# A change to a kernel

A Trainium2 kernel in raw Bass. Each change is traced through the code before it is run; then its result is given, and at the end why.

## The inputs

From the reference program:

~~~python
D_MODEL = 1024
BATCH = 1
SEQ = 256
DEPTH = 2
HEAD_DIM = 64
N_HEADS_A = 8
N_HEADS_B = 8
D_ATTN = (N_HEADS_A + N_HEADS_B) * HEAD_DIM
D_ATTN_IN = 3 * D_ATTN + N_HEADS_B
MOBA_BLOCK = 256
MOBA_TOPK = 3
MOBA_QCHUNK = 32
FOX_QBLOCK = 128
REL_BUCKETS = 32
REL_MAX_DIST = 128
SGU_CHUNK = 128
SGU_GROUPS = 8
SGU_WIDTH = D_MODEL
D_FF = 2816
PLE_DIM = 256
N_EVEN = (DEPTH + 1) // 2
N_ODD = DEPTH // 2
DN_ALPHA = (2.0 * DEPTH) ** 0.25
DN_BETA = (8.0 * DEPTH) ** -0.25
LN_EPS = 1e-5
NEG_INF = -1e30
kernel_name = "hybrid_moba_fox_gmlp_macaron_deepnorm"
_drawn_inputs = setup_inputs
def setup_inputs(seed: int = 0) -> dict:
    key = jax.random.key(seed)
    ks = jax.random.split(key, 20)
    D = D_MODEL
    def nrm(k, shape, s):
        return jax.random.normal(k, shape, jnp.float32) * s
    return {
        "x": nrm(ks[0], (BATCH, SEQ, D), 1.0),
        "p": nrm(ks[1], (DEPTH, BATCH, SEQ, PLE_DIM), 1.0),
        "ln_g": 1.0 + nrm(ks[2], (DEPTH, 3, D), 0.02),
        "ln_b": nrm(ks[3], (DEPTH, 3, D), 0.02),
        "ffn_w_gate": nrm(ks[4], (DEPTH, 2, D, D_FF), D ** -0.5),
        "ffn_w_up": nrm(ks[5], (DEPTH, 2, D, D_FF), D ** -0.5),
        "ffn_w_down": nrm(ks[6], (DEPTH, 2, D_FF, D), DN_BETA * D_FF ** -0.5),
        "attn_w_in": nrm(ks[7], (N_EVEN, D, D_ATTN_IN), D ** -0.5),
        "attn_b_f": jax.random.uniform(ks[8], (N_EVEN, N_HEADS_B), jnp.float32, 2.0, 6.0),
        "attn_w_out": nrm(ks[9], (N_EVEN, D_ATTN, D), DN_BETA * D_ATTN ** -0.5),
        "rel_bias": nrm(ks[10], (REL_BUCKETS, N_HEADS_A), 0.5),
        "sgu_w_in": nrm(ks[11], (N_ODD, D, 2 * SGU_WIDTH), D ** -0.5),
        "sgu_b_in": nrm(ks[12], (N_ODD, 2 * SGU_WIDTH), 0.02),
        "sgu_ln_g": 1.0 + nrm(ks[13], (N_ODD, SGU_WIDTH), 0.02),
        "sgu_ln_b": nrm(ks[14], (N_ODD, SGU_WIDTH), 0.02),
        "sgu_w_s": nrm(ks[15], (N_ODD, SGU_GROUPS, SGU_CHUNK, SGU_CHUNK), SGU_CHUNK ** -0.5),
        "sgu_b_s": 1.0 + nrm(ks[16], (N_ODD, SGU_GROUPS, SGU_CHUNK), 0.1),
        "sgu_w_out": nrm(ks[17], (N_ODD, SGU_WIDTH, D), DN_BETA * SGU_WIDTH ** -0.5),
        "ple_w_proj": nrm(ks[18], (DEPTH, PLE_DIM, D), PLE_DIM ** -0.5),
        "ple_w_gate": nrm(ks[19], (DEPTH, D, D), D ** -0.5),
    }
def setup_inputs(seed=0):
    import zlib
    import numpy as np
    out = dict(_drawn_inputs(seed))
    spreads = {}
    factors = {'rel_bias': 3.184, 'sgu_b_in': 8.0, 'sgu_ln_g': 8.0, 'sgu_ln_b': 8.0, 'sgu_b_s': 2.843}
    for name, (base, spread) in spreads.items():
        noise = np.random.default_rng([zlib.crc32(name.encode()), seed]).standard_normal(out[name].shape)
        drawn = base * np.exp(spread * noise) if base else spread * noise
        out[name] = __import__('jax').numpy.asarray(drawn.astype(out[name].dtype))
    for name, factor in factors.items():
        out[name] = (out[name] * factor).astype(out[name].dtype)
    return out
~~~

## The kernel

This version passes the check below. Parts that the changes do not touch are left out, as marked.

~~~python
import math
from contextlib import ExitStack
import numpy as np
import concourse.bass as bass
from concourse import mybir
F32 = mybir.dt.float32
F32R = mybir.dt.float32r
ALU = mybir.AluOpType
ACT = mybir.ActivationFunctionType
AXX = mybir.AxisListType.X
P = 128
D = 1024
S = 256
HALVES = S // P
KB = D // P
FF = 2816
FC = 256
NCH = FF // FC
HD = 64
HEADS = 8
PLE = 256
# ... lines 22 to 27 stand in the diff
PHASES = [("ffn", 0, 0), ("attn", 0, 1), ("ffn", 0, 2), ("ple", 0, 0),
          ("ffn", 1, 0), ("sgu", 1, 1), ("ffn", 1, 2), ("ple", 1, 0)]
SGU_ORDER = [2, 3, 0, 1]
PAIR = [(0, 0), (1, 0), (0, 1), (1, 1)]
# ... lines 32 to 39 stand in the diff
    ("head", n) for n in range(15, 2 * 8 + 2)] + [("oT", 1, 0), ("oT", 1, 1)]
def attn_tp_uses():
    uses, count = {}, [0, 0]
    for e in ATTN_ORDER:
        if e[0] in ("turn", "oT"):
# ... lines 45 to 47 left out
        elif e[0] == "head" and e[1] >= 1 and e[1] <= 2 * HEADS:
            banks = [(("probs", e[1] - 1), (e[1] - 1) % 2)]
        else:
            banks = []
        for key, bank in banks:
# ... lines 53 to 62 stand in the diff
    for kind, _, s in PHASES:
        out.append(dict(now))
        now = {k: now[k] + per[kind][k] for k in now}
        if kind == "ffn" and s == 2:
# ... lines 67 to 69 left out
def build(nc, bucket_onehot, x_in, p_in, ln_g, ln_b, w_gate, w_up, w_down, attn_w_in, attn_b_f, attn_w_out,
# ... lines 71 to 75 left out
    for k, (kind, _, _) in enumerate(PHASES):
# ... lines 77 to 80 left out
    with ExitStack() as ctx:
        def sb(name, shape, dt=F32, where=ctx):
            return where.enter_context(nc.sbuf_tensor(name, shape, dt))
        def sem(name):
            return ctx.enter_context(nc.semaphore(name))
# ... lines 86 to 90 left out
        x_tok = sb("x_tok", [P, HALVES, D])
        t_tok = sb("t_tok", [P, HALVES, D])
        xT_hi = sb("xT_hi", [P, KB, S], F32R)
        xT_lo = sb("xT_lo", [P, KB, S], F32R)
# ... lines 95 to 100 stand in the diff
        p_tok = sb("p_tok", [P, HALVES, PLE])
        probs = sb("probs", [P, 2, 384])
        logits = sb("logits", [P, 2, 384])
        probsT = sb("probsT", [P, 2, 384])
        ident = sb("ident", [P, P])
# ... lines 106 to 116 left out
        stats = small[:, 112:136].rearrange("p (h n) -> p h n", h=2)
# ... lines 118 to 131 left out
        with ExitStack() as region:
            u_sgu = sb("u_sgu", [P, HALVES, D], where=region)
            v_sgu = sb("v_sgu", [P, HALVES, D], where=region)
            ws_tok = sb("ws_tok", [P, HEADS, P], where=region)
            ws_T = sb("ws_T", [P, HEADS, P], where=region)
        region_end = sb("region_tail", [P, 2, 2 * D + 2 * D])
# ... lines 138 to 144 stand in the diff
        c_hi = sb("c_hi", [HEADS, S + P], F32R)
        c_lo = sb("c_lo", [HEADS, S + P], F32R)
        sel_r = sb("sel_r", [HEADS, HEADS * P], F32R)
        lf = head_c[:, :].rearrange("p (n s) -> p n s", s=S)
        acc = [ctx.enter_context(nc.psum_tensor(f"acc{h}", [P, 2, 512], F32)) for h in range(2)]
        gu = [ctx.enter_context(nc.psum_tensor(f"gu{h}", [P, 512], F32)) for h in range(2)]
        tp = [ctx.enter_context(nc.psum_tensor(f"tp{h}", [P, 512], F32)) for h in range(2)]
        heads_out = [[acc[1][:, 0, :], acc[1][:, 1, :]], [gu[0][:, :], gu[1][:, :]]]
        raw_a, raw_b, raw_d = sem("raw_a"), sem("raw_b"), sem("raw_d")
        high_a, high_b, high_d = sem("high_a"), sem("high_b"), sem("high_d")
# ... lines 155 to 160 stand in the diff
        tp_hi = [sem("tp_hi0"), sem("tp_hi1")]
        tp_taken = [sem("tp_taken0"), sem("tp_taken1")]
        act_done = sem("act_done")
        tok_ready = sem("tok_ready")
        acc_read = sem("acc_read")
        x_loaded, p_loaded = [sem("x_loaded0"), sem("x_loaded1")], sem("p_loaded")
        ln_loaded = sem("ln_loaded")
        var_ready, rstd_ready = sem("var_ready"), sem("rstd_ready")
        step = sem("step")
        const_ready, pool_step = sem("const_ready"), sem("pool_step")
        bias_in, bias_mm, bias_sb, bias_st, bias_ld, bias_flip, bias_done = (
            sem("bias_in"), sem("bias_mm"), sem("bias_sb"), sem("bias_st"), sem("bias_ld"), sem("bias_flip"),
            sem("bias_done"))
        f_loaded, f_hi, f_split, f_mm, f_exp, f_arg, f_ln, f_cum = (
            sem("f_loaded"), sem("f_hi"), sem("f_split"), sem("f_mm"), sem("f_exp"),
            sem("f_arg"), sem("f_ln"), sem("f_cum"))
        s_full, s_taken, p_ready, pv_done = sem("s_full"), sem("s_taken"), sem("p_ready"), sem("pv_done")
# ... lines 178 to 183 stand in the diff
        def g_source(k, c, part):
            kind, i, s = PHASES[k]
            rows = slice(4 * part, 4 * part + 4)
            if kind == "ffn":
                cols = bass.DynSlice(c * FC, FC)
# ... lines 189 to 200 left out
        def _(sp):
            def load_half(n, k, c, part):
# ... lines 203 to 205 left out
                for b, cols, src in g_source(k, c, part):
                    sp.dma_start(raw[:, b, cols], src).then_inc(loaded, 16)
# ... lines 208 to 251 left out
        def _(pe):
            def product(dst, hi, lo, w_hi, w_lo, first=True, last=True):
                for b in range(len(hi)):
                    pe.matmul(dst, hi[b], w_hi[b], start=first and b == 0, stop=False)
                    pe.matmul(dst, hi[b], w_lo[b], start=False, stop=False)
                    done = pe.matmul(dst, lo[b], w_hi[b], start=False, stop=last and b == len(hi) - 1)
                return done
            def g_piece(slot, h, dst, k_from, k_to):
                tok = slice(h * P, (h + 1) * P)
                ks = range(k_from, k_to)
                return product(dst, [xT_hi[:, b, tok] for b in ks], [xT_lo[:, b, tok] for b in ks],
                               [g_hi[:, slot, b, :] for b in ks], [g_lo[:, slot, b, :] for b in ks],
                               first=k_from == 0, last=k_to == KB)
            def g_product(n, slot, h, dst, operand_wait=None, between=None):
                first = isinstance(n, int) and n == 0 and h == 0
                for part in range(2):
                    if operand_wait is not None:
# ... lines 269 to 274 left out
                    done = g_piece(slot, h, dst, 2 if first and part == 0 else 4 * part, 4 * part + 4)
                    if part == 0 and between is not None:
                        between()
                done.then_inc(g_done, 1)
# ... lines 279 to 293 stand in the diff
                if not (isinstance(use, int) and use == 0):
                    pe.wait_ge(tp_taken[bank], use)
                for q, src in enumerate(srcs):
                    rows = src.shape[0]
                    done = pe.transpose(tp[bank][0:src.shape[1], rows * q:rows * q + rows], src,
                                        ident[0:rows, 0:rows])
                done.then_inc(tp_full[bank], 1)
            def token_transposes(src, h, use, needs):
                for j in range(2):
                    pe.wait_ge(*needs[j])
                    transposes(j, use, [src[:, h, 512 * j + P * q:512 * j + P * q + P] for q in range(4)])
            def xT_wait(h, use):
                for j in range(2):
                    pe.wait_ge(tp_taken[j], use[h] + 1)
# ... lines 308 to 313 stand in the diff
                token_transposes(x_tok, 1, 1, [(x_loaded[1], 16)] * 2)
            for k, (kind, i, s) in enumerate(PHASES):
                B = bases[k]
                g0, d0, u0, t0, x0, a0 = (B[q] for q in ("g", "d", "u", "t", "x", "a"))
                if kind == "ffn":
# ... lines 319 to 337 stand in the diff
                        up(0, 0, 0, between=half1)
                    else:
                        up(0, 0, 0)
                        half1()
                    xT_wait(1, use)
                    up(0, 0, 1)
                    if k == 0:
# ... lines 345 to 376 stand in the diff
                    for n, (j, h) in enumerate(PAIR):
                        if n < 2:
                            bank_free(j, u0)
# ... lines 380 to 383 left out
                        if n == 3 and k + 1 < len(PHASES):
                            ln_turn(0, x0, (t0, t0 + 1))
# ... lines 386 to 394 stand in the diff
                if kind == "attn":
                    def scores(n):
                        g, hh, sl = n // HEADS, n % HEADS, n % 2
                        rows, blk = slice(HD * (hh % 2), HD * (hh % 2) + HD), 4 * g + hh // 2
                        if n == 0:
                            pe.wait_ge(f_arg, 1)
                        if hh == 0:
                            for b in range(2):
# ... lines 403 to 408 stand in the diff
                                          start=start, stop=False)
                        for i_q, cols in ((1, slice(0, S)), (0, slice(S, S + P))):
                            done = pe.matmul(acc[0][:, sl, cols], qT[rows, blk, i_q * P:i_q * P + P],
                                             kT[rows, blk, 0:cols.stop - cols.start], start=g == 0,
                                             stop=g == 0 or i_q == 0)
                        done.then_inc(s_full, 1)
                    def probs_turn(n):
                        pe.wait_ge(p_ready, n + 1)
                        bank, at = tp_of[("probs", n)]
                        transposes(bank, t0 + at, [probs[:, bank, P * q:P * q + P] for q in range(3)])
                    def values(n):
                        g, hh, sl = n // HEADS, n % HEADS, n % 2
                        pe.wait_ge(tp_taken[sl], t0 + tp_of[("probs", n)][1] + 1)
# ... lines 422 to 432 left out
                    for e in ATTN_ORDER:
# ... lines 434 to 470 left out
                        if e[0] == "oT":
                            j, h = e[1:]
                            pe.wait_ge(tok_ready, x0 + 2 * j + h + 1)
                            transposes(h, t0 + tp_of[e][1],
                                       [t_tok[:, h, 512 * j + P * q:512 * j + P * q + P] for q in range(4)])
                    out0, y_turn = g0 + 6, None
                    after = (t0 + 5 + HEADS + 2, t0 + 5 + HEADS + 3)
                    def y_wait(j, h):
                        pe.wait_ge(tp_taken[h], t0 + tp_of[("oT", j, h)][1] + 1)
                if kind == "sgu":
                    def mix(h):
                        pe.wait_ge(vn_ready, 2 * (h + 1))
                        for g in range(HEADS):
                            done = pe.matmul(acc[h][:, g // 4, P * (g % 4):P * (g % 4) + P], ws_T[:, g, :],
# ... lines 485 to 491 stand in the diff
                        bank_free(n % 2, u0 + n // 2)
# ... lines 493 to 511 stand in the diff
                    for n, (j, h) in enumerate(PAIR):
                        if n == 2 and y_turn is not None:
                            y_turn(1)
                        if n == 3:
                            ln_turn(0, x0 + 4, after)
# ... lines 517 to 522 left out
        def _(act):
            def copy(dst, src, scale=1.0):
                return act.activation(dst, src, ACT.Copy, scale=scale)
            def hi_g(n, part):
                raw, loaded, done = ((rawA, raw_a, high_a), (rawB, raw_b, high_b))[part]
                hi_g_into(n, n % 2, part)
            def hi_g_into(n, slot, part):
                raw, loaded, done = ((rawA, raw_a, high_a), (rawB, raw_b, high_b))[part]
                act.wait_ge(loaded, 32 * n + 32)
                if not (isinstance(n, int) and n < 2):
                    act.wait_ge(g_done, g_used(n - 2))
                copy(g_hi[:, slot, 4 * part:4 * part + 4, :], raw[:, :, :]).then_inc(done, 1)
# ... lines 535 to 539 left out
            def xT_high(h, use):
                for j in range(2):
                    xT_high_block(j, h, use + h, bank=j)
            def xT_high_block(j, h, use, bank):
                act.wait_ge(tp_full[bank], use + 1)
                copy(xT_hi[:, 4 * j:4 * j + 4, h * P:(h + 1) * P],
                     tp[bank][:, :].rearrange("p (b t) -> p b t", b=4)).then_inc(tp_hi[bank], 1)
            def hT_high(h, use, at=None):
                act.wait_ge(tp_full[h], use + 1)
                copy(hT_hi[:, h if at is None else at, :, :], tp[h][:, 0:2 * P].rearrange("p (b t) -> p b t", b=2)).then_inc(tp_hi[h], 1)
            xT_high(0, 0)
            act.wait_ge(raw_q, 32)
            copy(g_hi[:, 0, 0:2, :], rawA[:, 0:2, :]).then_inc(high_q, 1)
            act.wait_ge(raw_a, 32)
            copy(g_hi[:, 0, 2:4, :], rawA[:, 2:4, :]).then_inc(high_a, 1)
# ... lines 555 to 557 left out
            for k, (kind, i, s) in enumerate(PHASES):
                B = bases[k]
                g0, d0, u0, t0, x0, a0 = (B[q] for q in ("g", "d", "u", "t", "x", "a"))
                last_phase = k + 1 == len(PHASES)
                if kind == "ffn":
                    def gate(c, h, value=None):
                        act.wait_ge(g_done, 2 * c + (2 * g0 + h + 1))
                        act.activation(stage[:, h, 0:FC], gu[h][:, 0:FC], ACT.Silu).then_inc(act_done, 1)
                    def chunk(c, cs):
                        slot = (g0 + cs + 1) % 2
                        if k == 0 and cs == 0:
                            half1()
                        hi_g_into(c + (g0 + 1), slot, 0)
                        if k > 0 and cs == 0:
# ... lines 572 to 584 stand in the diff
                    c = NCH - 1
# ... lines 586 to 602 stand in the diff
                    def half1(use=use):
                        xT_high(1, use)
                if kind == "ple":
# ... lines 606 to 608 left out
                    for n, (j, h) in enumerate(PAIR):
                        if n == 2:
                            half1()
                        act.wait_ge(g_done, 2 * g0 + n + 1)
                        if n >= 2:
                            act.wait_ge(tok_ready, x0 + n - 1)
                        act.activation(stage[:, j, :], gu[j][:, :], ACT.Sigmoid).then_inc(act_done, 1)
# ... lines 616 to 621 left out
                if kind == "attn":
                    for e in ATTN_ORDER:
                        if e[0] == "g":
                            c, h = e[1:]
                            hi_g(g0 + c + 1, h)
                            act.wait_ge(g_done, 2 * (g0 + c) + h + 1)
                            if c % 3 == 2:
                                g = c // 3
                                copy(v_att[:, h, 512 * g:512 * g + 512], gu[h][:, :]).then_inc(gu_taken[h], 1)
                            else:
                                if c > 0:
                                    before = {1: 0, 3: 1, 4: 3}[c]
                                    act.wait_ge(tp_full[h], t0 + tp_of[("turn", before, h)][1] + 1)
                                copy(stage[:, h, :], gu[h][:, :], SCALE if c % 3 == 0 else 1.0)\
                                    .then_inc(gu_taken[h], 1)
# ... lines 637 to 644 stand in the diff
                            act.wait_ge(f_arg, 2)
                            act.activation(lf[:, 5, :], lf[:, 4, :], ACT.Ln).then_inc(f_ln, 1)
                        elif e[0] == "head":
                            n = e[1]
                            if n < 2 * HEADS:
                                b = n % 2
                                act.wait_ge(s_taken, n + 1)
                                for q, cols in ((0, slice(0, S)), (1, slice(S, S + P))):
                                    done = act.activation(probs[:, b, cols], logits[:, b, cols], ACT.Exp,
                                                          bias=neg_max[:, b, q:q + 1],
                                                          accum_out=row_sum[:, 1 - q, n:n + 1])
                                done.then_inc(p_ready, 1)
                            if 1 <= n <= 2 * HEADS:
                                b, at = tp_of[("probs", n - 1)]
                                act.wait_ge(tp_full[b], t0 + at + 1)
                                if n >= 3:
                                    act.wait_ge(pv_done, n - 2)
                                copy(probsT[:, b, :], tp[b][:, 0:384]).then_inc(tp_taken[b], 1)
# ... lines 663 to 668 left out
                    after, end = g0 + 8, t0 + 5 + HEADS + 2
                if kind == "sgu":
                    def gelu(n, dst, cols):
                        act.wait_ge(gu_taken[n % 2], u0 + n // 2 + 1)
                        act.activation(dst[:, cols[0], 512 * cols[1]:512 * cols[1] + 512], stage[:, n % 2, :],
                                       ACT.Gelu_apprx_tanh).then_inc(act_done, 1)
                    hi_g(g0 + 1, 0)
                    half1()
# ... lines 677 to 686 stand in the diff
                    hi_g(g0 + 3, 0)
                    gelu(3, v_sgu, (1, 1))
                    hi_g(g0 + 3, 1)
                    gelu(4, u_sgu, (0, 0))
                    gelu(5, u_sgu, (0, 1))
# ... lines 692 to 703 stand in the diff
                    hi_g(after, 1)
                    def half1(use=end):
                        xT_high(1, use)
        @block.vector
        def _(dve):
# ... lines 709 to 713 left out
            def low(dst, src, hi):
                return dve.tensor_tensor(dst, src, hi.bitcast(F32), ALU.subtract)
            def lo_g_into(n, slot, part):
                raw, high, done = ((rawA, high_a, split_a), (rawB, high_b, split_b))[part]
                ks = slice(4 * part, 4 * part + 4)
                dve.wait_ge(high, n + 1)
                low(g_lo[:, slot, ks, :], raw[:, :, :], g_hi[:, slot, ks, :]).then_inc(done, 1)
            def lo_g(n, part):
                lo_g_into(n, n % 2, part)
            def lo_d(m, slot):
                dve.wait_ge(high_d, m + 1)
                low(d_lo[:, slot, :, :], rawD[:, :, :], d_hi[:, slot, :, :]).then_inc(split_d, 1)
            def xT_low(h, use):
                for j in range(2):
                    xT_low_block(j, h, use + h, bank=j)
            def xT_low_block(j, h, use, bank):
                dve.wait_ge(tp_hi[bank], use + 1)
                part = (slice(None), slice(4 * j, 4 * j + 4), slice(h * P, (h + 1) * P))
                low(xT_lo[part], tp[bank][:, :].rearrange("p (b t) -> p b t", b=4), xT_hi[part])\
                    .then_inc(tp_taken[bank], 1)
            def hT_low(h, use, at=None):
                at = h if at is None else at
# ... lines 736 to 748 stand in the diff
                cols = slice(512 * j, 512 * j + 512)
                link(dve.scalar_tensor_tensor(out=src[:, cols], in0=src[:, cols], scalar=mean_var[:, h, 0:1],
                                              in1=gamma[:, cols], op0=ALU.subtract, op1=ALU.mult))
                if j == 0:
# ... lines 753 to 774 stand in the diff
            dve.wait_ge(high_a, 1)
            low(g_lo[:, 0, 2:4, :], rawA[:, 2:4, :], g_hi[:, 0, 2:4, :]).then_inc(split_a, 1)
            lo_g(0, 1)
            light = True
            half1_steps = (lambda: xT_low(1, 0),)
            def half1():
                for part in half1_steps:
# ... lines 782 to 787 stand in the diff
                    def gated(c, h):
                        dve.wait_ge(act_done, 2 * c + (a0 + h + 1))
                        dve.scalar_tensor_tensor(out=stage[:, h, FC:2 * FC], in0=stage[:, h, 0:FC], scalar=0.5,
                                                 in1=gu[h][:, FC:2 * FC], op0=ALU.mult, op1=ALU.mult)\
                            .then_inc(gu_taken[h], 1)
                    def chunk(c, cs):
                        slot = (g0 + cs + 1) % 2
# ... lines 795 to 799 left out
                        lo_g_into(c + (g0 + 1), slot, 0)
                        if cs == 0 and light:
                            if k > 0:
                                half1()
# ... lines 804 to 820 stand in the diff
                    c = NCH - 1
# ... lines 822 to 841 stand in the diff
                    light = False
# ... lines 843 to 850 stand in the diff
                    low_1()
                    for n, (j, h) in enumerate(PAIR):
                        cols = slice(512 * j, 512 * j + 512)
                        if n == 2 and not last_phase:
                            lo_g(g0 + 2, 0)
                        if n % 2 == 0:
                            dve.wait_ge(d_done, 2 * d0 + h + 1)
# ... lines 858 to 861 left out
                        dve.tensor_tensor(x_tok[:, h, cols], x_tok[:, h, cols], stage[:, j, :], ALU.add)\
                            .then_inc(tok_ready, 1)
# ... lines 864 to 868 left out
                if kind == "attn":
                    def group_out(g):
                        dve.wait_ge(pv_done, HEADS * (g + 1))
                        cols = slice(HEADS * g, HEADS * g + HEADS)
# ... lines 873 to 968 left out
                if kind == "sgu":
# ... lines 970 to 1015 left out
                    for part in range(2):
                        lo_g(g0 + 5, part)
# ... lines 1018 to 1026 stand in the diff
                    light = False
                    half1_steps = norm_half1(r0, ln0, (g_done, 2 * out0 + 4), end)
        @block.gpsimd
        def _(pool):
            pool.memset(ident[:, :], 0.0).then_inc(pool_step, 1)
            pool.wait_ge(pool_step, 1)
            pool.affine_select(out=ident[:, :], in_=ident[:, :], compare_op=ALU.not_equal, fill=1.0, base=0,
                               pattern=[[-1, P]], channel_multiplier=1).then_inc(const_ready, 1)
            pool.memset(flip[:, :], 0.0).then_inc(pool_step, 1)
            pool.wait_ge(pool_step, 2)
            pool.affine_select(out=flip[:, :], in_=flip[:, :], compare_op=ALU.not_equal, fill=1.0, base=1 - P,
                               pattern=[[1, P]], channel_multiplier=1).then_inc(const_ready, 1)
            pool.dma_start(rel_sb[:, :], rel_bias).then_inc(bias_in, 16)
            pool.dma_start(onehot_sb, bucket_onehot).then_inc(bias_in, 16)
            pool.memset(neg_half, -0.5).then_inc(pool_step, 1)
            def load_ln(ln):
                g, b = [(ln_g[i, s], ln_b[i, s]) for i, s in ((0, 0), (0, 1), (0, 2), (1, 0))][ln] if ln < 4 \
                    else ((sgu_ln_g[0], sgu_ln_b[0]), (ln_g[1, 1], ln_b[1, 1]), (ln_g[1, 2], ln_b[1, 2]))[ln - 4]
                for dst, src in ((gamma, g), (beta, b)):
                    pool.dma_start(dst[:, :], src.partition_broadcast(P)).then_inc(ln_loaded, 16)
# ... lines 1047 to 1049 left out
                pool.dma_start(wf_raw[:, :, :], attn_w_in[0].rearrange("(b p) n -> p b n", p=P)
                               [:, :, 6 * 512:6 * 512 + HEADS]).then_inc(f_loaded, 16)
                pool.dma_start(bs_col, sgu_b_s[0].rearrange("g t -> t g")).then_inc(rows_loaded, 16)
# ... lines 1053 to 1064 stand in the diff
            pool.wait_ge(bias_st, 16)
            ln_end = []
            for k, (kind, _, _) in enumerate(PHASES):
                if kind == "ffn":
# ... lines 1069 to 1073 left out
            for ln in range(total["ln"]):
                for h in range(HALVES):
                    pool.wait_ge(var_ready, 2 * ln + h + 1)
                    pool.tensor_tensor(rstd[:, h:h + 1], var_eps[:, h:h + 1], neg_half, ALU.pow)\
                        .then_inc(rstd_ready, 1)
                    if ln == 0 and h == 0:
                        pool.wait_ge(d_done, 2 * NCH)
# ... lines 1081 to 1085 left out
                if ln == 3:
# ... lines 1087 to 1089 left out
                    pool.affine_select(out=ws_tok[:, :, :], in_=ws_tok[:, :, :], compare_op=ALU.is_ge, fill=0.0,
                                       base=0, pattern=[[0, HEADS], [-1, P]], channel_multiplier=1)\
# ... lines 1092 to 1124 left out
~~~

## The check

Each version is built for the chip and then run in the instruction-level simulator with its race detector on. The run must end, and the outputs must be finite and agree with the reference within bounds. A version can fail by a data race, a semaphore race, a deadlock, NaN or inf, wrong values, a read of memory that it has not written, or a refusal by the build. The simulator fills memory that was never written with NaN and refuses most reads of bytes that still belong to an earlier tile. The race detector takes semaphore waits and drains, with what follows from them, as order. Queue order serves between TensorE's matmuls and transposes, except in the row-tile case below; on another engine it does not order a compute instruction's write after an earlier compute instruction's read, whatever the distance. It also counts as data races, when nothing orders them, two engines on one PSUM bank and 32-partition quadrant, reads included; two matmuls from different row tiles of one tiling mode into one bank and quadrant; and two Pool instructions in which different Q7 cores both read or both write the same 16 partitions, the cores being counted from each operand's start partition. A wait on an engine's compute instruction covers its earlier compute instructions. Most reads of SBUF or PSUM bytes last written under another tensor's name are refused, padding included.

## Change 1, to the kernel above

~~~diff
--- before.py
+++ after.py
@@ -22,6 +22,7 @@
 DEPTH = 2
 ALPHA = (2.0 * DEPTH) ** 0.25
 EPS = 1e-5
+WARM = 10
 NEG = -1e30
 SCALE = HD ** -0.5
 BUCKETS = 32
@@ -32,8 +33,8 @@
 ATTN_ORDER = [
     ("g", 0, 0), ("half1",), ("flip",), ("g", 0, 1), ("turn", 0, 0), ("forget",),
     ("g", 1, 0), ("turn", 0, 1), ("exp",), ("g", 1, 1), ("turn", 1, 0), ("log",),
-    ("g", 2, 0), ("turn", 1, 1), ("g", 2, 1),
-    ("g", 3, 0), ("head", 0), ("g", 3, 1), ("turn", 3, 0), ("cT",), ("head", 1),
+    ("g", 2, 0), ("turn", 1, 1), ("g", 2, 1), ("cT",),
+    ("g", 3, 0), ("head", 0), ("g", 3, 1), ("turn", 3, 0), ("head", 1),
     ("g", 4, 0), ("turn", 3, 1), ("head", 2), ("g", 4, 1), ("turn", 4, 0), ("head", 3), ("head", 4),
     ("g", 5, 0), ("turn", 4, 1), ("head", 5), ("head", 6), ("g", 5, 1), ("head", 7), ("head", 8),
 ] + [("head", n) for n in range(9, 13)] + [("oT", 0, 0), ("head", 13), ("head", 14), ("oT", 0, 1)] + [
@@ -53,10 +54,12 @@
             uses[key] = (bank, count[bank])
             count[bank] += 1
     return uses
+def p_use(s, c, h):
+    return 1 if s == 2 and c >= 2 - h else 0
 def phase_bases():
     per = {"ffn": dict(g=NCH, d=NCH, u=NCH, t=NCH + 2, v=NCH + 2, a=2 * NCH, x=4, r=4, ln=1),
            "attn": dict(g=8, d=0, u=6, t=5 + HEADS + 2 + 2, v=4, a=0, x=8, r=4, ln=1),
-           "sgu": dict(g=6, d=0, u=4, t=1 + 2 + 2, v=4, a=8, x=8, r=4, ln=2),
+           "sgu": dict(g=6, d=0, u=4, t=2 + 2, v=4, a=8, x=8, r=4, ln=2),
            "ple": dict(g=2, d=1, u=2, t=2, v=2, a=4, x=4, r=0, ln=0)}
     now = dict(g=0, d=0, u=0, t=2, v=2, a=0, x=0, r=0, ln=0)
     out = []
@@ -95,6 +98,8 @@
         stage = sb("stage", [P, HALVES, 512])
         hT_hi = sb("hT_hi", [P, 3, 2, P], F32R)
         hT_lo = sb("hT_lo", [P, 3, 2, P], F32R)
+        pT_hi = sb("pT_hi", [P, HALVES, 2, P], F32R)
+        pT_lo = sb("pT_lo", [P, HALVES, 2, P], F32R)
         gamma = sb("gamma", [P, D])
         beta = sb("beta", [P, D])
         bias_tab = sb("bias_tab", [P, 2048])
@@ -138,7 +143,6 @@
         del region_end
         causal = sb("causal", [P, S])
         causal_c = sb("causal_c", [P, 2, 384])
-        sel = sb("sel", [HEADS, HEADS * P])
         rel_sb = sb("rel_sb", [BUCKETS, HEADS])
         onehot_sb = probs[0:BUCKETS, :, :].rearrange("p a b -> p (a b)")[:, 0:512]
         bias_row_sb = logits[0:HEADS, :, :].rearrange("p a b -> p (a b)")[:, 0:512]
@@ -155,6 +159,7 @@
         raw_q, high_q, split_q = sem("raw_q"), sem("high_q"), sem("split_q")
         split_a, split_b, split_d = sem("split_a"), sem("split_b"), sem("split_d")
         g_done = sem("g_done")
+        d_first = sem("d_first")
         d_done = sem("d_done")
         gu_taken = [sem("gu_taken0"), sem("gu_taken1")]
         tp_full = [sem("tp_full0"), sem("tp_full1")]
@@ -178,6 +183,7 @@
         ws_loaded, vn_ready, mix_done, sgu_bias_ld, ws_raw = (
             sem("ws_loaded"), sem("vn_ready"), sem("mix_done"), sem("sgu_bias_ld"),
             sem("ws_raw"))
+        ws_turned, ws_taken = sem("ws_turned"), sem("ws_taken")
         rows_loaded = sem("rows_loaded")
         out_done = sem("out_done")
         block = ctx.enter_context(nc.Block())
@@ -279,15 +285,16 @@
             def bank_free(bank, uses):
                 if not (isinstance(uses, int) and uses == 0):
                     pe.wait_ge(gu_taken[bank], uses)
-            def d_product(m, slot, h, first, last, js=(0, 1), at=None):
-                at = h if at is None else at
+            def d_product(m, slot, h, hi, lo, first, last, js=(0, 1)):
                 pe.wait_ge(split_d, m + 1)
                 for j in js:
                     cols = slice(512 * j, 512 * j + 512)
-                    done = product(acc[h][:, j, :], [hT_hi[:, at, b, :] for b in range(2)],
-                                   [hT_lo[:, at, b, :] for b in range(2)],
+                    done = product(acc[h][:, j, :], [hi[:, b, :] for b in range(2)],
+                                   [lo[:, b, :] for b in range(2)],
                                    [d_hi[:, slot, b, cols] for b in range(2)],
                                    [d_lo[:, slot, b, cols] for b in range(2)], first=first, last=last)
+                    if j == 0 and last:
+                        done.then_inc(d_first, 1)
                 if 1 in js:
                     done.then_inc(d_done, 1)
             def transposes(bank, use, srcs):
@@ -308,6 +315,8 @@
             def ln_turn(h, x0, use):
                 token_transposes(x_tok, h, use[h], [(tok_ready, x0 + 2 * h + j + 1) for j in range(2)])
             pe.wait_ge(const_ready, 1)
+            for _ in range(WARM):
+                pe.matmul(acc[0][:, 0, 0:P], ident[:, :], ident[:, :], start=True, stop=True)
             use = (0, 1)
             token_transposes(x_tok, 0, 0, [(x_loaded[0], 16)] * 2)
             def half1():
@@ -319,19 +328,22 @@
                     def up(c, cs, h, between=None):
                         bank_free(h, u0 + c)
                         g_product(g0 + c, (g0 + cs) % 2, h, gu[h][:, :], between=between)
-                    def turn(c, h):
+                    def turn(c, cs, h):
                         pe.wait_ge(gu_taken[h], u0 + c + 1)
-                        transposes(h, t0 + c, [stage[:, h, FC + P * b:FC + P * b + P] for b in range(2)])
+                        transposes(h, t0 + c + p_use(s, cs, h), [stage[:, h, FC + P * b:FC + P * b + P] for b in range(2)])
                     def down(c, cs, h, js=(0, 1)):
-                        pe.wait_ge(tp_taken[h], t0 + c + 1)
-                        d_product(d0 + c, (d0 + cs) % 2, h, first=cs == 0, last=cs == NCH - 1, js=js,
-                                  at=2 if h == 1 and cs == NCH - 1 else h)
+                        pe.wait_ge(tp_taken[h], t0 + c + 1 + p_use(s, cs, h))
+                        if k == 0 and cs == 0 and h == 1:
+                            pe.wait_ge(bias_sb, 1)
+                        at = 2 if h == 1 and cs == NCH - 1 else h
+                        d_product(d0 + c, (d0 + cs) % 2, h, hT_hi[:, at], hT_lo[:, at], first=cs == 0,
+                                  last=cs == NCH - 1, js=js)
                     def chunk(c, cs):
                         up(c, cs, 0)
-                        turn(c - 1, 1)
+                        turn(c - 1, cs - 1, 1)
                         down(c - 1, cs - 1, 0)
                         up(c, cs, 1)
-                        turn(c, 0)
+                        turn(c, cs, 0)
                         down(c - 1, cs - 1, 1)
                     xT_wait(0, use)
                     if k == 0 or PHASES[k - 1][0] == "ple":
@@ -345,32 +357,30 @@
                         pe.wait_ge(bias_in, 32)
                         pe.matmul(acc[1][0:HEADS, 1, :], rel_sb[:, :], onehot_sb, start=True,
                                   stop=True).then_inc(bias_mm, 1)
-                    turn(0, 0)
-                    if k == 0:
-                        pe.wait_ge(bias_sb, 1)
+                    turn(0, 0, 0)
                     chunk(1, 1)
+                    if s == 2:
+                        pe.wait_ge(p_loaded, 16 * (i + 1))
+                        for h in range(HALVES):
+                            transposes(h, t0 + 2 - h, [p_tok[:, h, P * b:P * b + P] for b in range(2)])
                     with pe.Fori(0, (NCH - 3) // 2) as r:
                         for e in range(2):
                             chunk(r * 2 + (2 + e), 2 + e)
                     c = NCH - 1
                     up(c, c, 0)
-                    turn(c - 1, 1)
+                    turn(c - 1, c - 1, 1)
                     down(c - 1, c - 1, 0)
-                    turn(c, 0)
+                    turn(c, c, 0)
                     bank_free(1, u0 + c)
                     g_piece((g0 + c) % 2, 1, gu[1][:, :], 0, 2)
                     down(c, c, 0)
                     g_piece((g0 + c) % 2, 1, gu[1][:, :], 2, KB).then_inc(g_done, 1)
                     down(c - 1, c - 1, 1, (0,))
-                    turn(c, 1)
+                    turn(c, c, 1)
                     down(c - 1, c - 1, 1, (1,))
-                    use = (t0 + NCH, t0 + NCH + (2 if s == 2 else 1))
+                    use = (t0 + NCH + p_use(s, c, 0), t0 + NCH + p_use(s, c, 1) + 1)
                     ln_turn(0, x0, use)
                     down(c, c, 1)
-                    if s == 2:
-                        pe.wait_ge(p_loaded, 16 * (i + 1))
-                        for h in range(HALVES):
-                            transposes(h, t0 + NCH + 1, [p_tok[:, h, P * b:P * b + P] for b in range(2)])
                     def half1(x0=x0, use=use):
                         ln_turn(1, x0, use)
                 if kind == "ple":
@@ -386,9 +396,9 @@
                         g_product(g0 + j, (g0 + j) % 2, h, gu[j][:, :])
                         if n == 1:
                             half1()
-                            d_product(d0, d0 % 2, 0, first=True, last=True)
+                            d_product(d0, d0 % 2, 0, pT_hi[:, 0], pT_lo[:, 0], first=True, last=True)
                         if n == 2:
-                            d_product(d0, d0 % 2, 1, first=True, last=True)
+                            d_product(d0, d0 % 2, 1, pT_hi[:, 1], pT_lo[:, 1], first=True, last=True)
                     use = (t0, t0 + 1)
                     def half1(x0=x0, use=use):
                         ln_turn(1, x0, use)
@@ -403,6 +413,8 @@
                                 pe.wait_ge(tp_taken[b], t0 + tp_of[("turn", 3 * g + 1, b)][1] + 1)
                         if n >= 2:
                             pe.wait_ge(s_taken, n - 1)
+                        if n == HEADS:
+                            pe.wait_ge(const_ready, 4)
                         if g == 1:
                             for start, c_part in ((True, c_hi), (False, c_lo)):
                                 pe.matmul(acc[0][:, sl, 0:S + P], sel_r[:, hh * P:hh * P + P], c_part[:, :],
@@ -485,7 +497,7 @@
                                              v_sgu[:, h, P * g:P * g + P], start=True, stop=True)
                         done.then_inc(mix_done, 1)
                     def y_turn(h):
-                        token_transposes(t_tok, h, t0 + 1 + h, [(tok_ready, x0 + 2 * h + j + 1) for j in range(2)])
+                        token_transposes(t_tok, h, t0 + h, [(tok_ready, x0 + 2 * h + j + 1) for j in range(2)])
                     for n, (c, h) in enumerate([(0, 0), (0, 1), (1, 0), (1, 1)] + [(2 + j, h) for j, h in PAIR]):
                         if c == 0:
                             xT_wait(h, use)
@@ -493,19 +505,19 @@
                         g_product(g0 + c, (g0 + c) % 2, h, gu[n % 2][:, :])
                         if n == 0:
                             half1()
-                        if n == 1:
                             pe.wait_ge(ws_loaded, 1)
-                            for b in range(2):
-                                transposes(b, t0, [ws_tok[:, 4 * b + q, :] for q in range(4)])
+                            for g in range(HEADS):
+                                done = pe.transpose(acc[0][:, g // 4, P * (g % 4):P * (g % 4) + P],
+                                                    ws_tok[:, g, :], ident[:, :])
+                            done.then_inc(ws_turned, 1)
                         if n == 5:
-                            for b in range(2):
-                                pe.wait_ge(tp_taken[b], t0 + 1)
+                            pe.wait_ge(ws_taken, 1)
                             mix(0)
                         if n == 6:
                             y_turn(0)
                         if n == 7:
                             mix(1)
-                    use, out0, after = (t0 + 1, t0 + 2), g0 + 4, (t0 + 3, t0 + 4)
+                    use, out0, after = (t0, t0 + 1), g0 + 4, (t0 + 2, t0 + 3)
                     def y_wait(j, h, use=use):
                         pe.wait_ge(tp_taken[j], use[h] + 1)
                 if kind in ("attn", "sgu"):
@@ -572,13 +584,18 @@
                             half1()
                         gate(c, 0)
                         if cs > 0:
-                            hT_high(1, c + (t0 - 1))
+                            hT_high(1, c + (t0 - 1 + p_use(s, cs - 1, 1)))
                         hi_d(c + d0, (d0 + cs) % 2)
                         hi_g_into(c + (g0 + 1), slot, 1)
                         gate(c, 1)
-                        hT_high(0, c + t0)
+                        hT_high(0, c + (t0 + p_use(s, cs, 0)))
                     chunk(0, 0)
                     chunk(1, 1)
+                    if s == 2:
+                        for h in range(HALVES):
+                            act.wait_ge(tp_full[h], t0 + 3 - h)
+                            copy(pT_hi[:, h, :, :], tp[h][:, 0:2 * P].rearrange("p (b t) -> p b t", b=2))\
+                                .then_inc(tp_hi[h], 1)
                     with act.Fori(0, (NCH - 3) // 2) as r:
                         for e in range(2):
                             chunk(r * 2 + (2 + e), 2 + e)
@@ -586,17 +603,13 @@
                     hi_g(g0 + NCH, 0)
                     hi_d(d0 + c, (d0 + c) % 2)
                     gate(c, 0)
-                    hT_high(1, t0 + c - 1)
+                    hT_high(1, t0 + c - 1 + p_use(s, c - 1, 1))
                     hi_g(g0 + NCH, 1)
-                    hT_high(0, t0 + c)
+                    hT_high(0, t0 + c + p_use(s, c, 0))
                     gate(c, 1)
-                    hT_high(1, t0 + c, at=2)
-                    use = t0 + NCH
+                    hT_high(1, t0 + c + p_use(s, c, 1), at=2)
+                    use = t0 + NCH + p_use(s, c, 0)
                     xT_high(0, use)
-                    if s == 2:
-                        for h in range(HALVES):
-                            hT_high(h, use + 1)
-                        use += 1
                     if k == 0:
                         act.wait_ge(f_loaded, 16)
                         copy(wf_hi[:, :, :], wf_raw[:, :, :]).then_inc(f_hi, 1)
@@ -637,8 +650,6 @@
                         elif e[0] == "half1":
                             half1()
                         elif e[0] == "exp":
-                            act.wait_ge(const_ready, 4)
-                            copy(sel_r[:, :], sel[:, :])
                             act.wait_ge(f_arg, 1)
                             act.activation(lf[:, 3, :], lf[:, 2, :], ACT.Exp).then_inc(f_exp, 1)
                         elif e[0] == "log":
@@ -677,10 +688,10 @@
                     gelu(0, v_sgu, (0, 0))
                     hi_g(g0 + 1, 1)
                     gelu(1, v_sgu, (1, 0))
+                    act.wait_ge(ws_turned, 1)
                     for b in range(2):
-                        act.wait_ge(tp_full[b], t0 + 1)
-                        copy(ws_T[:, 4 * b:4 * b + 4, :],
-                             tp[b][:, :].rearrange("p (b t) -> p b t", b=4)).then_inc(tp_taken[b], 1)
+                        done = copy(ws_T[:, 4 * b:4 * b + 4, :], acc[0][:, b, :].rearrange("p (b t) -> p b t", b=4))
+                    done.then_inc(ws_taken, 1)
                     hi_g(g0 + 2, 0)
                     hi_g(g0 + 2, 1)
                     gelu(2, v_sgu, (0, 1))
@@ -692,12 +703,12 @@
                     hi_g(g0 + 4, 0)
                     hi_g(g0 + 4, 1)
                     gelu(6, u_sgu, (1, 0))
-                    xT_high(0, t0 + 1)
+                    xT_high(0, t0)
                     gelu(7, u_sgu, (1, 1))
                     for part in range(2):
                         hi_g(g0 + 5, part)
-                    xT_high(1, t0 + 1)
-                    after, end = g0 + 6, t0 + 3
+                    xT_high(1, t0)
+                    after, end = g0 + 6, t0 + 2
                 if kind in ("attn", "sgu"):
                     hi_g(after, 0)
                     xT_high(0, end)
@@ -736,13 +747,15 @@
                 dve.wait_ge(tp_hi[h], use + 1)
                 low(hT_lo[:, at, :, :], tp[h][:, 0:2 * P].rearrange("p (b t) -> p b t", b=2), hT_hi[:, at, :, :])\
                     .then_inc(tp_taken[h], 1)
-            def ln_stats(src, h):
-                for j in range(2):
-                    done = dve.bn_stats(stats[:, h, 6 * j:6 * j + 6], src[:, 512 * j:512 * j + 512])
+            def ln_moments(h, done):
                 link(done)
                 link(dve.bn_aggr(mean_var[:, h, :], stats[:, h, :]))
                 dve.tensor_scalar(var_eps[:, h:h + 1], mean_var[:, h, 1:2], EPS, None, ALU.add)\
                     .then_inc(var_ready, 1)
+            def ln_stats(src, h):
+                for j in range(2):
+                    done = dve.bn_stats(stats[:, h, 6 * j:6 * j + 6], src[:, 512 * j:512 * j + 512])
+                ln_moments(h, done)
             def ln_apply(src, dst, h, ln, j, ready):
                 if j == 0 and h == 0:
                     dve.wait_ge(ln_loaded, 32 * (ln + 1))
@@ -753,22 +766,20 @@
                     dve.wait_ge(rstd_ready, 2 * ln + h + 1)
                 dve.scalar_tensor_tensor(out=dst[:, cols], in0=src[:, cols], scalar=rstd[:, h:h + 1],
                                          in1=beta[:, cols], op0=ALU.mult, op1=ALU.add).then_inc(ready, 1)
-            def residual_stats(h, r0, done):
+            def residual(h, j, r0, done):
                 dve.wait_ge(*done)
-                for j in range(2):
-                    dve.scalar_tensor_tensor(out=t_tok[:, h, 512 * j:512 * j + 512],
-                                             in0=x_tok[:, h, 512 * j:512 * j + 512], scalar=ALPHA,
-                                             in1=acc[h][:, j, :], op0=ALU.mult, op1=ALU.add)\
-                        .then_inc(acc_read, 1)
-                dve.wait_ge(acc_read, r0 + 2 * h + 2)
-                ln_stats(t_tok[:, h, :], h)
+                cols = slice(512 * j, 512 * j + 512)
+                dve.scalar_tensor_tensor(out=t_tok[:, h, cols], in0=x_tok[:, h, cols], scalar=ALPHA,
+                                         in1=acc[h][:, j, :], op0=ALU.mult, op1=ALU.add).then_inc(acc_read, 1)
+                dve.wait_ge(acc_read, r0 + 2 * h + j + 1)
+                return dve.bn_stats(stats[:, h, 6 * j:6 * j + 6], t_tok[:, h, cols])
             def x_apply(h, ln, j):
                 ln_apply(t_tok[:, h, :], x_tok[:, h, :], h, ln, j, tok_ready)
             def norm_half1(r0, ln, done, use):
                 def apply():
                     for j in range(2):
                         x_apply(1, ln, j)
-                return lambda: residual_stats(1, r0, done), apply, lambda: xT_low(1, use)
+                return lambda: ln_moments(1, residual(1, 1, r0, done)), apply, lambda: xT_low(1, use)
             xT_low(0, 0)
             dve.wait_ge(high_q, 1)
             low(g_lo[:, 0, 0:2, :], rawA[:, 0:2, :], g_hi[:, 0, 0:2, :]).then_inc(split_q, 1)
@@ -782,6 +793,7 @@
                     part()
             for k, (kind, i, s) in enumerate(PHASES):
                 B = bases[k]
+                f0 = sum(kind in ("ffn", "ple") for kind, _, _ in PHASES[:k])
                 g0, d0, u0, t0, v0, a0, x0, r0, ln0 = (B[q] for q in ("g", "d", "u", "t", "v", "a", "x", "r", "ln"))
                 last_phase = k + 1 == len(PHASES)
                 if kind == "ffn":
@@ -804,17 +816,22 @@
                             gated(c, 0)
                         if cs > 0:
                             gated(c, 0)
-                            hT_low(1, c + (v0 - 1))
+                            hT_low(1, c + (v0 - 1 + p_use(s, cs - 1, 1)))
                         lo_d(c + d0, (d0 + cs) % 2)
                         lo_g_into(c + (g0 + 1), slot, 1)
                         gated(c, 1)
-                        hT_low(0, c + v0)
+                        hT_low(0, c + (v0 + p_use(s, cs, 0)))
                     chunk(0, 0)
                     if k == 0:
                         dve.wait_ge(bias_mm, 1)
                         link(dve.tensor_copy(bias_row_sb, acc[1][0:HEADS, 1, :]))
                         dve.memset(bias_row_sb[:, S:512], NEG).then_inc(bias_sb, 1)
                     chunk(1, 1)
+                    if s == 2:
+                        for h in range(HALVES):
+                            dve.wait_ge(tp_hi[h], v0 + 3 - h)
+                            low(pT_lo[:, h, :, :], tp[h][:, 0:2 * P].rearrange("p (b t) -> p b t", b=2),
+                                pT_hi[:, h, :, :]).then_inc(tp_taken[h], 1)
                     with dve.Fori(0, (NCH - 3) // 2) as r:
                         for e in range(2):
                             chunk(r * 2 + (2 + e), 2 + e)
@@ -822,20 +839,18 @@
                     lo_g(g0 + NCH, 0)
                     lo_d(d0 + c, (d0 + c) % 2)
                     gated(c, 0)
-                    hT_low(1, v0 + c - 1)
-                    hT_low(0, v0 + c)
+                    hT_low(1, v0 + c - 1 + p_use(s, c - 1, 1))
+                    hT_low(0, v0 + c + p_use(s, c, 0))
                     lo_g(g0 + NCH, 1)
-                    residual_stats(0, r0, (d_done, 2 * (d0 + c)))
+                    residual(0, 0, r0, (d_first, 2 * f0 + 1))
+                    ln_moments(0, residual(0, 1, r0, (d_done, 2 * (d0 + c))))
                     x_apply(0, ln0, 0)
                     gated(c, 1)
                     x_apply(0, ln0, 1)
-                    hT_low(1, v0 + c, at=2)
-                    use = v0 + NCH
+                    hT_low(1, v0 + c + p_use(s, c, 1), at=2)
+                    use = v0 + NCH + p_use(s, c, 0)
                     xT_low(0, use)
-                    if s == 2:
-                        for h in range(HALVES):
-                            hT_low(h, use + 1)
-                        use += 1
+                    residual(1, 0, r0, (d_first, 2 * f0 + 2))
                     if k == 0:
                         dve.wait_ge(f_hi, 1)
                         low(wf_lo[:, :, :], wf_raw[:, :, :], wf_hi[:, :, :]).then_inc(f_split, 1)
@@ -843,8 +858,8 @@
                     half1_steps = norm_half1(r0, ln0, (d_done, 2 * (d0 + NCH)), use)
                 if kind == "ple":
                     stats_1, apply_1, low_1 = half1_steps
+                    stats_1()
                     lo_g(g0 + 1, 0)
-                    stats_1()
                     lo_g(g0 + 1, 1)
                     apply_1()
                     lo_d(d0, d0 % 2)
@@ -1018,9 +1033,11 @@
                     xT_low(1, v0)
                     ln0, out0, end = ln0 + 1, g0 + 4, v0 + 2
                 if kind in ("attn", "sgu"):
-                    residual_stats(0, r0, (g_done, 2 * out0 + 2))
+                    residual(0, 0, r0, (g_done, 2 * out0 + 1))
+                    ln_moments(0, residual(0, 1, r0, (g_done, 2 * out0 + 2)))
                     for j in range(2):
                         x_apply(0, ln0, j)
+                    residual(1, 0, r0, (g_done, 2 * out0 + 3))
                     lo_g(out0 + 2, 0)
                     xT_low(0, end)
                     lo_g(out0 + 2, 1)
@@ -1053,12 +1070,12 @@
             pool.dma_start(bf_col, attn_b_f.rearrange("o n -> n o")).then_inc(rows_loaded, 16)
             pool.dma_start(p_tok[:, :, :], p_in[0, 0].rearrange("(h p) n -> p h n", p=P)).then_inc(p_loaded, 16)
             pool.memset(causal[:, :], 0.0).then_inc(pool_step, 1)
-            pool.memset(sel[:, :], 0.0).then_inc(pool_step, 1)
+            pool.memset(sel_r[:, :].bitcast(F32), 0.0).then_inc(pool_step, 1)
             pool.wait_ge(pool_step, 5)
             pool.affine_select(out=causal[:, :], in_=causal[:, :], compare_op=ALU.is_ge, fill=NEG, base=P,
                                pattern=[[-1, S]], channel_multiplier=1).then_inc(const_ready, 1)
-            sel_v = sel[:, :].rearrange("p (n t) -> p n t", t=P)
-            pool.affine_select(out=sel_v, in_=sel_v, compare_op=ALU.not_equal, fill=1.0, base=0,
+            sel_v = sel_r[:, :].rearrange("p (n t) -> p n t", t=P)
+            pool.affine_select(out=sel_v, in_=sel_v.bitcast(F32), compare_op=ALU.not_equal, fill=1.0, base=0,
                                pattern=[[-1, HEADS], [0, P]], channel_multiplier=1).then_inc(const_ready, 1)
             pool.wait_ge(bias_sb, 1)
             pool.dma_start(bias_rows, bias_row_sb).then_inc(bias_st, 16)
~~~

### Trace

1. The hunks, in order.
- `WARM = 10`, and ten fp32 matmuls of `ident` into `acc[0][:, 0, 0:P]`.
- `("cT",)` moves ahead of `("g", 3, 0)`.
- `p_use` is added, and sgu `t` goes from 5 to 4.
- `pT_hi` and `pT_lo` are added; `sel` goes, and Pool builds `sel_r` in place.
- New semaphores are `d_first`, `ws_turned` and `ws_taken`.
- `d_product` takes its operands as arguments and increments `d_first`.
- The `bias_sb` wait moves into `down`; the p transposes move to just after `chunk(1, 1)`.
- PE gains `const_ready >= 4` at head 8, and ACT loses it with the `sel_r` copy.
- The `ws_tok` transposes move from `tp` to `acc[0]`.
- `residual_stats` is split into `residual(h, j)` and `ln_moments`; in ple `stats_1()` moves before `lo_g`.

2. Space. `pT_hi` and `pT_lo` each take 2·2·128·4 = 2048 bytes per partition, 4096 together. `sel` took 8·128·4 = 4096. The net is zero, and three semaphores are added.

3. Warm matmuls. They follow `pe.wait_ge(const_ready, 1)`, so `ident` is written. Nothing reads the result; `down(0, 0, 0)` later starts the bank with `first=cs == 0`. Both writers are PE, full-height tiles, and the Trainium skill's tensor engine page says matmuls start and complete in program order. This closes.

4. Does the turn numbering hold with s == 2? Bank 0 sees turn(0,0) at t0, turn(1,0) at t0+1, p at `t0 + 2 - h` = t0+2, then turn(2,0) at 2+t0+`p_use(2,2,0)` = t0+3. Bank 1 sees turn(0,1) at t0, p at t0+1, then turn(1,1), issued in chunk 2, at 1+t0+`p_use(2,1,1)` = t0+2.
ACT waits t0+3 and t0+2 for p (`t0 + 3 - h`), then `hT_high(1, c + (t0 - 1 + p_use(s, cs - 1, 1)))` at c=2 gives use t0+2. DVE repeats this from v0. In the loops `cs` is 2 or 3, so `p_use` is 1 for every later trip, turn(1,1) included. The last chunk gives t0+11 on each bank; `use` is (t0+12, t0+13), ACT takes t0+12 and DVE v0+12. The numbering agrees on all three engines. The adjustment for s == 2 in `phase_bases` is left out, but the number of uses is unchanged.

5. Can the p turn stall? PE waits `p_loaded` 16·(i+1) earlier than before. The first load is queued by Pool early. The line issuing the second is left out; nothing printed ties it to phase 6. ACT and DVE reach p after their own `chunk(1, 1)`, which PE's chunk 1 feeds. Chunk 2's turn(1,1) needs `tp_taken[1] >= t0+2`, met by DVE's low of p for h = 1. No cycle appears.

6. Who orders the `pT` reads in ple? `d_product` waits `split_d` at m+1. That increment is DVE's `lo_d(d0, d0 % 2)`, later than `pT_lo`, which waited on ACT's `tp_hi`. Both halves are covered. The rewrite in phase 6 follows `tp_full` from PE turns issued after the phase 3 reads, so the reuse is ordered.

7. `down` and the bias bank. DVE reads `acc[1][0:HEADS, 1, :]` before `bias_sb`. The first PE write to acc[1] after it is `down(0, 0, 1)`, which now waits `bias_sb`; `down(0, 0, 0)` touches only acc[0]. DVE does the bias before its chunk 1, needing only `bias_mm`. Closed by `if k == 0 and cs == 0 and h == 1`.

8. `d_first` counts. It rises where `j == 0 and last`: twice per ffn, once for each h in `down(c, c, h)`, and twice per ple. `f0` counts both kinds, so the waits are 2·f0+1 and 2·f0+2. In phase 0 they are 1 and 2; in phase 4 f0 = 3 (phases 0, 2, 3), giving 7 and 8. PE alone increments it. The split `down(c - 1, c - 1, 1, (0,))` has `last` false.

9. Does the early read share a bank with PE? `acc[h]` is [P, 2, 512] fp32, so each j is a 2 KiB bank. After `d_first`, PE writes j = 1 of that half, `gu`, `tp` and, after half 0's, `acc[1]`. DVE reads j = 0 only. j = 1 still waits on `d_done`. No bank conflict follows.

10. Does `residual(1, 0)` close a cycle in ffn? It waits on `down(c, c, 1)`, which PE issues after `ln_turn(0)`. That needs both `x_apply(0, …)` steps, and `down` needs `hT_low(1, …, at=2)`. All are earlier on DVE, and `xT_low(0, use)` too. In ple, `stats_1()` waits on the same `down`, which needs nothing from ple.

11. `acc_read` values run r0+1, +2, +3, +4 in issue order, matching r=4. The two `bn_stats` write separate six-column parts; `link(done)` on the second covers the first. The wait on `acc_read` orders t_tok before each `bn_stats`.

12. attn and sgu outputs. PAIR gives n=0 (0,0), n=1 (1,0), n=2 (0,1), n=3 (1,1) as (j,h). Waits 2·out0+1, +2, +3, +4 match acc[0] j0, acc[0] j1, acc[1] j0, acc[1] j1. `residual(1, 0)` overwrites t_tok half 1; PE's `y_turn(1)` precedes n=2's product, so +3 covers that read. n=2 needs `xT_low(1, v0)`, already issued on DVE. n=3's `ln_turn(0)` needs only `x_apply(0)`, also earlier.

13. sgu transposes in acc[0]. They follow `half1()`, whose `tok_ready` wait lies after every DVE read of acc[0]. Eight 128-column results fill two banks. ACT waits `ws_turned`, copies, and increments `ws_taken` on the second copy; PE waits it before `mix(0)`. Could `ws_loaded` come too late at n=0? Pool produces it under `ln == 3`, after serving the `rstd` that half1 also needs; its inner lines are left out, with no visible dependence on n=1.
Turns: y at t0 and t0+1, LN at t0+2 and t0+3. ACT's `xT_high(0, t0)`, `xT_high(1, t0)` and `end = t0 + 2` agree; DVE's v count never included the weights.

14. `sel_r`. Pool memsets it as the fifth `pool_step`, waits 5, and `affine_select` writes it as F32R, the fourth `const_ready`. PE waits 4 before the first head of group 1. The values 0 and 1 are exact, and the final writer carries the F32R type that matmul reads. The Trainium skill does not say whether this output type is refused. ACT's removed wait also gave DVE a path to `causal`; DVE's own waits are left out.

15. `cT` earlier. The use counts per bank come from `ATTN_ORDER` through `tp_of`, so all users renumber together. `log` still precedes it. The engines' `cT` bodies are left out; no printed wait is put out of order.

16. Weighing: no fault follows from the printed lines. The riskiest new access is DVE's read of `acc[h][:, 0, :]` while PE fills the other bank, closed by `d_first` on the last matmul of j = 0. Residual doubt lies in the F32R `affine_select` and the unseen waits around `causal` and `cT`. The forecast is a pass.

Verdict before the run: it passes the check (chance of passing: 81 in 100).

### Result

The version failed with a data race.

~~~text
RaceCondition: Single-core race (core 0)
READ(hT_hi) without proper synchronization with prior op WRITE(hT_hi) which is Activation instruction #204, but this READ is only synchronized with Activation instructions through #203.
Prior Instruction I-4363 : ACT Activation wait:S[tp_full0]>=R[Activation_tmp_4360] out=[dt.float32r@hT_hi_set:[[768, 128], [1, 256]]] in=[dt.float32@tp0_set:[[512, 128], [1, 256]], 0, 1, 0] func=ActivationFunctionType.Copy  update:S[tp_hi0]++1
Current Instruction I-1873 :  PE Matmult wait:S[split_d]>=R[PE_tmp_1870] out=[dt.float32@acc0_set:[[1024, 128], [1, 512]]] in=[dt.float32r@d_hi_set:[[4096, 128], [1, 512]], dt.float32r@hT_hi_set:[[768, 128], [1, 128]]] start_tensor_calc=False stop_tensor_calc=False tile_size=(128, 128) tile_position=(0, 0) 
~~~

## Trying a fix

A PE matmul reading `hT_hi` is ordered only through Activation #203, while #204, an `hT_high(0, …)` copy (`tp_full0`, `tp_hi0`), wrote that slot. In `chunk(c, cs)`, `down(c - 1, cs - 1, 0)` waits `tp_taken[0] >= t0 + c + p_use(s, cs - 1, 0)`. The loop passes `cs` = 2 at e = 0 on every trip, so the term stays 0. That suits chunk 1, but from r = 1 chunk 3 was turned at t0+4 and needs t0+5; the wait asks t0+4. The new `p_use` term in `down` is the slip. A repair needs one value right for every trip. Counting p from chunk 1 supplies it; `turn(1, 1, 1)` already waited for DVE's lows of both p halves. The other loop uses of `p_use` keep 1 on both parities, correctly.

~~~diff
--- before.py
+++ after.py
@@ -333,5 +333,5 @@
                         transposes(h, t0 + c + p_use(s, cs, h), [stage[:, h, FC + P * b:FC + P * b + P] for b in range(2)])
                     def down(c, cs, h, js=(0, 1)):
-                        pe.wait_ge(tp_taken[h], t0 + c + 1 + p_use(s, cs, h))
+                        pe.wait_ge(tp_taken[h], t0 + c + 1 + p_use(s, cs, 1))
                         if k == 0 and cs == 0 and h == 1:
                             pe.wait_ge(bias_sb, 1)
~~~

With h fixed at 1 the term is 0 for chunk 0 and 1 from chunk 1 on, so bank 0 waits t0+5 for chunk 3 and t0+11 for chunk 9. The h = 1 waits are unchanged. Chunk 1's stricter t0+3 is already implied by `turn(1, 1, 1)`, which waits for the later p half, so no cycle arises. No count or space changes. What remains is a fault hidden in the later sgu phase or the second p load. Chance of passing: 84 in 100.

The patched version passed the check.

The pass confirms that the short wait on bank 0 was the only fault the check met, and shows none behind it in sgu or the second p load; the patched version was not run on a chip. It cures the fault. No part of the change is given up, and no overlap either, since `turn(1, 1, 1)` already implies chunk 1's larger count. The call in `chunk` is another place to mend.

## Why change 1 failed

A loop body written once needs one offset that is right on every trip. It follows from the loop: `chunk(r * 2 + (2 + e), 2 + e)` runs `c` on but fixes `cs`, so one call of `down` serves chunks 1, 3, 5 and 7. Before the change no offset hung on `cs`: p's turns came after all of the chunks'. The overview page of the Trainium skill calls unsynchronised concurrent access a real hazard. A chip could read stale `hT_hi`, and `hT_lo` likewise (not run).

The trace in hindsight. Step 4 failed. It says "In the loops `cs` is 2 or 3, so `p_use` is 1 for every later trip, turn(1,1) included." That holds for the calls given `cs` itself, and for those given `cs - 1` with h = 1. It was not checked for `down(c - 1, cs - 1, 0)`, where the h = 0 threshold is 2. The step listed turn numbers and the ACT and DVE waits, but never computed the wait inside `down`; one middle trip, `down(3, 1, 0)`, would have shown it.

The conclusion "The numbering agrees on all three engines" was therefore false. Step 16's "no fault follows from the printed lines" was false too, since the wait in `down` and the loop that calls it are printed. It put the residual doubt in the F32R `affine_select` and the waits around `causal` and `cT`; the patched version keeps those lines and passes.

To carry over. When an offset on a semaphore count is chosen from the static index of a rolled loop, evaluate it for each call in the body, those that pass `cs - 1` included, on a second trip as well as the first, and compare the wait with the turn number that the producer used.
